# A change to a kernel

A Trainium2 kernel in raw Bass. Each change is traced through the code before it is run; then its result is given, and at the end why.

## The inputs

From the reference program:

~~~python
D_MODEL = 2048
BATCH = 1
SEQ = 256
DEPTH = 2
CHUNK = 64
Q_BLOCK = 128
HEAD_DIM = 128
EPS = 1e-6
A_HEADS = 6
A_DIM = A_HEADS * HEAD_DIM
B_HEADS = 6
B_Q_LORA = 512
B_KV_LORA = 256
B_NOPE = 128
B_ROPE = 64
B_V = 128
B_DIM = B_HEADS * B_V
ROPE_THETA = 10000.0
C_HEADS = 4
C_QK = 64
C_V = 2 * C_QK
C_DIM = C_HEADS * C_V
REL_BUCKETS = 32
REL_MAX_DIST = 128
D_MIX = A_DIM + B_DIM + C_DIM
IN_SIZES = (A_DIM, A_DIM, A_DIM, A_HEADS, A_DIM,
            B_Q_LORA, B_KV_LORA, B_ROPE, B_DIM,
            2 * C_HEADS * C_QK, 2 * C_HEADS * C_QK, C_DIM, C_DIM)
IN_OFFSETS = tuple(int(v) for v in np.cumsum(IN_SIZES)[:-1])
N_IN = int(sum(IN_SIZES))
DEPTH_2 = 1
HEAD_DIM_2 = 64
D_MIX_2 = D_MODEL
N_HEADS_A = (D_MIX_2 // 2) // HEAD_DIM_2
N_KV_A = N_HEADS_A // 4
WINDOW = 128
N_PREV_A = WINDOW // CHUNK
N_HEADS_B = (D_MIX_2 // 2) // HEAD_DIM_2
N_PREV_B = 8
REL_CLIP = 128
N_REL = 2 * REL_CLIP + 1
DA_Q = N_HEADS_A * HEAD_DIM_2
DA_KV = N_KV_A * HEAD_DIM_2
def setup_inputs(seed=0):
    out = dict(first_inputs(seed))
    for name, value in second_inputs(seed + 1).items():
        if name != "x":
            out[name + "_2"] = value
    return out
def setup_inputs(seed=0):
    import zlib
    import numpy as np
    out = dict(_drawn_inputs(seed))
    spreads = {}
    factors = {'norm_g': 3.295,
     'mla_q_norm_g': 8.0,
     'mla_kv_norm_g': 8.0,
     'lambda_q1': 4.225,
     'lambda_q2': 3.047,
     'lambda_k2': 3.991,
     'diff_subln_g': 7.998,
     'g_mix_2': 7.823,
     'sinks_a_2': 4.769,
     'rel_bias_b_2': 2.917,
     'g_out_a_2': 7.029,
     'g_out_b_2': 8.0,
     'g_ffn_2': 5.356,
     'b_router_group_2': 8.0,
     'b_router_expert_2': 6.731,
     'g_final_2': 8.435,
     'b_ada_final_2': 2.886}
    for name, (base, spread) in spreads.items():
        noise = np.random.default_rng([zlib.crc32(name.encode()), seed]).standard_normal(out[name].shape)
        drawn = base * np.exp(spread * noise) if base else spread * noise
        out[name] = __import__('jax').numpy.asarray(drawn.astype(out[name].dtype))
    for name, factor in factors.items():
        out[name] = (out[name] * factor).astype(out[name].dtype)
    return out
~~~

## The kernel

This version passes the check below. Parts that the changes do not touch are left out, as marked.

~~~python
from contextlib import ExitStack
import math
import numpy as np
import concourse.bass as bass
from concourse import mybir
F32 = mybir.dt.float32
F32R = mybir.dt.float32r
I32 = mybir.dt.int32
ALU = mybir.AluOpType
ACT = mybir.ActivationFunctionType
AX = mybir.AxisListType
P = 128
T = 256
TT = T // P
D = 2048
# ... lines 16 to 26 left out
HALF = CHUNK_ELEMS // 2
# ... lines 28 to 38 left out
    def __init__(self, before=None):
        self.order = {}
        self.before = before or {}
    def add(self, sem, event, it=0):
# ... lines 43 to 45 left out
    def at(self, sem, event, it=0, each=1):
        return each * self.order[sem][event, it]
class Chain:
    def __init__(self, eng, sem, start=0, it=0, per_iteration=0):
        self.eng, self.sem, self.n = eng, sem, 0
        self.start, self.it, self.per = start, it, per_iteration
    def link(self, ins):
        self.n += 1
        ins.then_inc(self.sem, 1)
        self.eng.wait_ge(self.sem, self.it * self.per + (self.start + self.n))
# ... lines 56 to 62 left out
def over_rms(pool, chain, sums, pair, mean, half, out):
    chain.link(pool.tensor_tensor(pair, sums[:, :, 0:2], sums[:, :, 2:4], ALU.add))
    chain.link(pool.tensor_tensor(mean, pair[:, :, 0], pair[:, :, 1], ALU.add))
    chain.link(pool.tensor_scalar(mean, mean, 1.0 / D, EPS, ALU.mult, ALU.add))
    return pool.tensor_tensor(out, mean, half, ALU.pow)
# ... lines 68 to 76 left out
def constants():
    i = np.arange(P)
    c0 = np.zeros((P, 3 * P + 1), np.float32)
# ... lines 80 to 89 left out
    half = 32
# ... lines 91 to 355 left out
def first_block(nc, whole, ctx, d, x, ssq_x, ssq_g, c0, mod):
# ... lines 357 to 442 left out
    sem = {}
# ... lines 444 to 446 left out
        sem[name] = whole.enter_context(nc.semaphore(f"b1_{name}"))
    def sb(name, shape, dt=F32):
        return ctx.enter_context(nc.sbuf_tensor(f"s1_{name}", shape, dt))
# ... lines 450 to 465 left out
    ssq_pair = sb("ssq_pair", [P, TT, 2])
    ssq = sb("ssq", [P, 8])
    rstd = sb("rstd", [P, 8])
    half = sb("half", [P, 8])
# ... lines 470 to 542 left out
    def x_done(eng, l):
# ... lines 544 to 568 left out
    def _(sp):
# ... lines 570 to 578 left out
        sp.dma_start(c0[:, :], d["c0"]).then_inc(sem["x_in0"], 16)
# ... lines 580 to 588 left out
        for n, (what, g) in enumerate(stream):
# ... lines 590 to 595 left out
            if (what, g) == ("w", (DEPTH - 1) * n_pieces + piece_at[("out", 2, 0)]):
                full(sp, ("value", "C", 3), DEPTH - 1)
                sp.dma_start(g_row[0], d["first_g"][:, 0:1536].to_broadcast([P, 1536])).then_inc(sem["consts"], 16)
                sp.dma_start(g_row[1], d["first_g"][:, 1536:D].to_broadcast([P, D - 1536])).then_inc(sem["consts"], 16)
# ... lines 600 to 609 left out
    def _(pool):
        pool.memset(half[:, :], -0.5).then_inc(sem["pool_chain"], 1)
        pool.wait_ge(sem["pool_chain"], 1)
        chain = Chain(pool, sem["pool_chain"], 1)
        for l in range(DEPTH):
            pool.wait_ge(sem["squared"], at("squared", (3, 1), l))
# ... lines 616 to 621 left out
            pool.tensor_tensor(rstd[:, 0:2], ssq[:, 0:2], half[:, 0:2], ALU.pow).then_inc(sem["rstd"], 1)
# ... lines 623 to 630 left out
            pool.tensor_tensor(rstd[:, 2:6], ssq[:, 2:6], half[:, 2:6], ALU.pow).then_inc(sem["rstd"], 1)
# ... lines 632 to 637 left out
            ins.then_inc(sem["bias"], 1)
    @block.scalar
    def _(act):
        act.preload_act_table_set(ACT_SET)
        act.wait_ge(sem["par_in"], 32)
        act.activation(c_col[:, 1, :], c_col[:, 0, :], ACT.Exp, scale=-1.0).then_inc(sem["setup_act"], 1)
        def split_head(g):
            ring = slot["w", g]
            act.wait_ge(sem[f"raw{ring}"], at(f"raw{ring}", ("w", g), 0, 16))
            for part in range(2):
                half_split_before(act, g, part)
                cols = slice(part * HALF, (part + 1) * HALF)
# ... lines 650 to 652 left out
        if True:
            chain = Chain(act, sem["act_chain"])
            for l, s in flat:
# ... lines 656 to 667 left out
                elif kind == "squares":
                    n = s[1]
                    for t in range(TT):
                        if l:
                            freed(act, ("out", n, t), l - 1)
                        if (n, t) != (0, 0):
                            act.wait_ge(sem["squared"], at("squared", (n, t), l) - 1)
                        act.activation(junk[:, 0:512], x[:, t, n * 512:(n + 1) * 512], ACT.Square,
                                       accum_out=ssq_x[:, t, n:n + 1]).then_inc(sem["squared"], 1)
                elif kind == "gained":
                    n = s[1]
                    for t in range(TT):
                        ev = ("gained", n, t)
                        act.wait_ge(sem["gained"], at("gained", (n, t), l))
                        act.wait_ge(sem["squared"], at("squared", ev, l) - 1)
                        act.activation(junk[:, 0:512], x[:, t, n * 512:(n + 1) * 512], ACT.Square,
                                       accum_out=ssq_g[:, t, n:n + 1]).then_inc(sem["squared"], 1)
                elif kind == "turn_x":
# ... lines 686 to 689 left out
                    for k in range(2):
                        f = 4 * n + k
                        ins = act.activation(mixed[:, f, :], ps[:, k * T:(k + 1) * T], ACT.Copy,
                                             scale=par_of("norm_g", l, f, f + 1))
# ... lines 694 to 707 left out
                elif kind == "piece":
# ... lines 709 to 713 left out
                    if what == "tok" and s[4] == 3:
                        b = s[3]
                        for t in range(TT):
# ... lines 717 to 723 left out
                            if (b, t) == (0, 0):
                                act.wait_ge(sem["squared"], at("squared", (3, 1), l))
                                act.wait_ge(sem["rstd"], at("rstd", "x", l))
# ... lines 727 to 741 left out
                    elif what == "low":
                        for u in range(4):
# ... lines 744 to 747 left out
                            for dst, src, scale in low_tiles(n):
                                where = nope_q[:, dst, :] if dst < 6 else nope_k[:, dst - 6, :] if dst < 12 \
                                    else rope[:, dst - 12, :]
                                ins = act.activation(where, ps[:, src * T:(src + 1) * T], ACT.Copy,
                                                     scale=bscale if scale else 1.0)
# ... lines 753 to 759 left out
                elif kind == "gate":
# ... lines 761 to 768 left out
                    act.activation(gs, gs, ACT.Exp, scale=-1.0).then_inc(sem["sigmoid"], 1)
# ... lines 770 to 780 left out
                elif kind == "forget":
                    act.wait_ge(sem["f_abs"], at("f_abs", 0, l))
                    chain.link(act.activation(f_row(3), f_row(2), ACT.Exp, scale=-1.0))
                    act.activation(f_row(4), f_row(3), ACT.Ln, bias=1.0).then_inc(sem["f_ln"], 1)
                elif kind == "cum_head":
                    act.wait_ge(sem["cum"], at("cum", 0, l))
                    act.wait_ge(sem["cum_zero"], 1)
                    for cols, keys in cum_parts:
                        ins = act.activation(cum_both[f_rows, cols], ncum[f_rows, keys], ACT.Copy)
                    ins.then_inc(sem["cum_head"], 1)
                elif kind == "score":
# ... lines 792 to 794 left out
                    act.activation(s_buf[:, sl, 0:P], s_buf[:, sl, 0:P], ACT.Exp, bias=stat[:, sl, 2:3],
                                   accum_out=stat[:, sl, 4:5])
                    act.activation(s_buf[:, sl, P:384], s_buf[:, sl, P:384], ACT.Exp, bias=stat[:, sl, 3:4],
# ... lines 798 to 805 left out
                elif kind == "subnorm":
                    ps = full(act, s, l)
                    act.activation(o_c[:, 2, :], ps[:, 0:T], ACT.Ln, bias=eps, scale=1.0 / P)\
                       .then_inc(free_sem(s, l), 1)
                    freed(act, s, l)
                    act.activation(o_c[:, 2, :], o_c[:, 2, :], ACT.Exp, scale=-0.5).then_inc(sem["orstd"], 1)
# ... lines 812 to 821 left out
            x_done(act, DEPTH - 1)
    @block.tensor
    def _(pe):
# ... lines 825 to 829 left out
        if True:
            for l, s in flat:
# ... lines 832 to 858 left out
                elif kind == "piece":
# ... lines 860 to 913 left out
                    elif what == "lowv":
                        halves.second(None)
                        for u in range(4):
# ... lines 917 to 919 left out
                            for k in range(2):
                                cols = slice(k * 768 + half_no * 384, k * 768 + half_no * 384 + 384)
                                tok = slice(t * P, (t + 1) * P)
                                ins = three(ps[:, 0:384], low_head[:, 4 + k, tok], low_tail[:, 4 + k, tok],
                                            wh[:, cols], wt[:, cols], k == 0, k == 1)
# ... lines 925 to 950 left out
                elif kind == "score":
# ... lines 952 to 968 left out
                    for t, out, n_keys in ((0, slice(0, P), P), (1, slice(P, 384), T)):
                        for m, (q, k) in enumerate(pairs):
# ... lines 971 to 1008 left out
            x_done(pe, DEPTH - 1)
    @block.vector
    def _(dve):
        chain = Chain(dve, sem["dve_chain"])
# ... lines 1013 to 1020 left out
        def split_tail(g):
            l, i = divmod(g, n_pieces)
            for part in range(2):
                dve.wait_ge(sem["head_split"], at("head_split", (i, part), l))
                half_split_before(dve, g, part)
                cols = slice(part * HALF, (part + 1) * HALF)
                dve.tensor_tensor(w_tail[:, g % SPLITS, cols], raw[:, slot["w", g], cols],
                                  w_head[:, g % SPLITS, cols].bitcast(F32), ALU.subtract)\
                   .then_inc(sem["tail_split"], 1)
        if True:
            for l, s in flat:
# ... lines 1032 to 1040 left out
                elif kind == "rel_out":
                    dve.wait_ge(sem["consts"], 16 * CONST_LOADS)
                    for m in range(DEPTH):
                        for j in range(2):
                            ins = dve.tensor_tensor_reduce(
                                out=lam_junk[:, 64 * (2 * m + j):64 * (2 * m + j + 1)],
                                in0=lam_in[:, m, 128 * j:128 * j + 64],
                                in1=lam_in[:, m, 128 * j + 64:128 * j + 128], scale=1.0, scalar=0.0,
# ... lines 1049 to 1072 left out
                elif kind == "gained":
# ... lines 1074 to 1076 left out
                    for t in range(TT):
                        dve.wait_ge(sem["squared"], at("squared", (n, t), l))
                        xs = x[:, t, n * 512:(n + 1) * 512]
                        dve.tensor_tensor(xs, xs, g_cols, ALU.mult).then_inc(sem["gained"], 1)
                elif kind == "x_diag":
                    dve.wait_ge(sem["rstd"], at("rstd", "x", l))
                    for t in range(TT):
                        ins = dve.tensor_scalar(diag[:, t, :], ident, rstd[:, t:t + 1], None, ALU.mult)
# ... lines 1085 to 1128 left out
                elif kind == "ada":
# ... lines 1130 to 1138 left out
                    dve.tensor_tensor_reduce(out=raw[:, ring, :], in0=raw[:, ring, :], in1=c_row[:, :], scale=1.0,
# ... lines 1140 to 1150 left out
                elif kind == "low_stats":
                    dve.wait_ge(sem["rstd"], at("rstd", "low", l))
                    full(dve, ("x_rows",), l)
                    for m in range(4):
                        ins = dve.tensor_scalar(diag[:, m, :], ident, rstd[:, 2 + m:3 + m], None, ALU.mult)
# ... lines 1156 to 1162 left out
                elif kind == "forget":
                    freed(dve, ("feat", "kr", 0), l)
                    if l == 0:
                        dve.tensor_tensor(head_of[both_rows, :], ident[both_rows, f_rows], ident[both_rows, tail_rows],
                                          ALU.add)
                        dve.tensor_scalar(cum_both[both_rows, :], c0[both_rows, 0:384], 0.0, None, ALU.mult)\
                           .then_inc(sem["cum_zero"], 1)
                    bias = par_of("b_forget", l)[f_rows, :]
                    dve.tensor_scalar(f_row(1), kr[f_rows, :], bias, 0.0, ALU.add, ALU.min)
                    chain.link(dve.tensor_scalar(f_row(0), kr[f_rows, :], bias, None, ALU.add))
# ... lines 1173 to 1179 left out
                elif kind == "cum_tail":
                    dve.wait_ge(sem["cum_head"], at("cum_head", 0, l))
                    for cols, keys in cum_parts:
                        ins = dve.tensor_tensor(cum_both[tail_rows, cols], ncum[f_rows, keys],
                                                cum_both[f_rows, cols].bitcast(F32), ALU.subtract)
                    ins.then_inc(sem["decay"], 1)
                elif kind == "rope":
# ... lines 1187 to 1190 left out
                    rows = slice(0, 64 if j == 3 else P)
                    src = kr[rows, :] if j == 3 else rope[:, j, :]
                    dve.tensor_tensor(o_c[rows, 0, :], ps[rows, 0:T], sin[rows, :], ALU.mult)\
                       .then_inc(free_sem(s, l), 1)
                    chain.link(dve.tensor_tensor(o_c[rows, 1, :], src, cos[rows, :], ALU.mult))
                    if j == 3:
                        dve.tensor_tensor(rope[64:P, 3, :], o_c[rows, 0, :], o_c[rows, 1, :], ALU.add)
                    dve.tensor_tensor(rope[rows, j, :], o_c[rows, 0, :], o_c[rows, 1, :], ALU.add)\
                       .then_inc(sem["roped"], 1)
                elif kind == "score":
# ... lines 1201 to 1206 left out
                    bias = {"A": fox_mask, "B": chunk_mask, "C": c_bias[:, h % 4, :]}[name]
                    if s[1:] == ("C", 0, 0):
                        dve.wait_ge(sem["bias"], 1)
                    ps = full(dve, s, l)
                    dve.memset(carrier[:, 0:1], 0.0)
                    dve.tensor_tensor_reduce(out=s_buf[:, sl, 0:P], in0=ps[:, 0:P], in1=bias[:, P:T], scale=1.0,
                                             scalar=LOWEST, op0=ALU.add, op1=ALU.max,
                                             accum_out=stat[:, sl, 0:1])
                    dve.tensor_tensor_reduce(out=s_buf[:, sl, P:384], in0=ps[:, P:384], in1=bias, scale=1.0,
# ... lines 1216 to 1272 left out
            x_done(dve, DEPTH - 1)
# ... lines 1274 to 1283 left out
def second_schedule():
# ... lines 1285 to 1308 left out
    last = next(n for n, s in enumerate(steps) if s[0] == "piece" and s[1] == last_feature)
# ... lines 1310 to 1318 left out
def second_attention(nc, whole, ctx, d, x, ssq_all, c0, mod, mod_dram, shared, first_slot, first_arrived, ring_sems,
# ... lines 1320 to 1327 left out
    score_no = {s[1:]: n for n, s in enumerate(scores)}
    turn_no = {s[1:]: n for n, s in enumerate(turns)}
# ... lines 1330 to 1369 left out
        for part in range(2):
# ... lines 1371 to 1376 left out
    for name in ("rstd", "diag", "affine", "bias", "gate_row"):
# ... lines 1378 to 1381 left out
    for s in steps:
# ... lines 1383 to 1388 left out
        elif kind == "x_rstd":
            tally.add("rstd", "x")
# ... lines 1391 to 1397 left out
        elif kind == "piece" and s[2] == "out" and s[4] == 3:
            for t in range(TT):
                tally.add("x_added", (s[3], t))
    at = tally.at
    sem = {name: ring_sems[name] if name in ring_sems else whole.enter_context(nc.semaphore(f"b2_{name}"))
           for name in list(tally.order) + ["dve_chain", "pool_chain", "consts", "first_normed", "rel_in", "mod_rows",
                                            "router_in", "router_w", "router_part", "x_squared"]}
    def sb(name, shape, dt=F32):
        return ctx.enter_context(nc.sbuf_tensor(f"s2_{name}", shape, dt))
# ... lines 1407 to 1415 left out
    ssq_pair = sb("ssq_pair", [P, 2 * TT, 2])
    ssq_x = ssq_all[:, TT:2 * TT, :]
    ssq = sb("ssq", [P, 4])
    rstd = sb("rstd", [P, 4])
    half = sb("half", [P, 4])
    gain = sb("gain", [P, 16])
    gate_row = sb("gate_row", [P, D])
# ... lines 1423 to 1437 left out
    ident, ones, eps = c0[:, 0:P], c0[:, P:2 * P], c0[:, 3 * P:3 * P + 1]
# ... lines 1439 to 1446 left out
    shift, scale = mod[:, 0, :], mod[:, 1, :]
# ... lines 1448 to 1480 left out
    def _(sp):
        for dst, src in ((par[:, :], d["par2"]), (c2, d["c2"])):
            sp.dma_start(dst, src).then_inc(sem["consts"], 16)
        for i in range(n_pieces):
# ... lines 1485 to 1487 left out
            if pieces[i][2:] == ("feat", "kb", 2):
                sp.wait_ge(sem["shifted"], at("shifted", ("A", 7, 1)))
                sp.wait_ge(sem["bias"], 1)
                sp.dma_start(early[:, 0:N_LATE], d["late"]).then_inc(sem["router_in"], 16)
            if i == RAW:
# ... lines 1493 to 1500 left out
                sp.dma_start(gate_row[:, :], mod_dram[2:3, :].to_broadcast([P, D]))\
                    .then_inc(sem["gate_row"], 16)
        full(sp, ("onorm", "B"))
        for half in range(2):
# ... lines 1505 to 1507 left out
    def _(pool):
        pool.memset(half[:, :], -0.5).then_inc(sem["pool_chain"], 1)
        chain = Chain(pool, sem["pool_chain"], 1)
        chain.link(pool.tensor_tensor(ssq_pair[:, :, :], ssq_all[:, :, 0:2], ssq_all[:, :, 2:4], ALU.add))
        chain.link(pool.tensor_tensor(ssq[:, 0:4], ssq_pair[:, :, 0], ssq_pair[:, :, 1], ALU.add))
        pool.tensor_scalar(ssq[:, 0:2], ssq[:, 0:2], 1.0 / D, None, ALU.mult)
        chain.link(pool.tensor_scalar(ssq[:, 2:4], ssq[:, 2:4], 1.0 / D, EPS, ALU.mult, ALU.add))
        chain.link(pool.tensor_scalar(ssq_pair[:, 0:2, 0], ssq[:, 2:4], EPS, None, ALU.mult))
        chain.link(pool.tensor_tensor(ssq[:, 0:2], ssq[:, 0:2], ssq_pair[:, 0:2, 0], ALU.add))
        pool.tensor_tensor(rstd[:, :], ssq[:, :], half[:, :], ALU.pow).then_inc(sem["rstd"], 1)
# ... lines 1518 to 1521 left out
        ins.then_inc(sem["bias"], 1)
        pool.wait_ge(sem["x_squared"], 1)
        over_rms(pool, chain, ssq_x, ssq_pair[:, 0:TT, :], ssq[:, 2:4], half[:, 2:4], shared["rstd3"][:, :])\
            .then_inc(sem["rstd"], 1)
    @block.scalar
    def _(act):
# ... lines 1528 to 1530 left out
        def split_head(i):
            act.wait_ge(sem[f"raw{i % RAW}"], at(f"raw{i % RAW}", i, 0, 16))
            for part in range(2):
                half_split_before(act, i, part)
                cols = slice(part * HALF, (part + 1) * HALF)
                act.activation(w_head[:, i % SPLITS, cols], raw[:, i % RAW, cols], ACT.Copy)\
                   .then_inc(sem["head_split"], 1)
        for s in steps:
            kind = s[0]
            if kind == "norm":
                split_head(0)
                act.wait_ge(sem["affine"], 1)
                for j in range(8):
                    if j % 2 == 0:
                        ps = full(act, ("norm", j))
                        for k in range(2):
                            f = 2 * j + k
                            ins = act.activation(mixed[:, f, :], ps[:, k * T:(k + 1) * T], ACT.Identity,
                                                 scale=gain[:, f:f + 1], bias=shift[:, f:f + 1])
# ... lines 1550 to 1553 left out
            elif kind == "piece":
# ... lines 1555 to 1558 left out
                if s[2:] == ("tok", 0, 0):
                    full(act, ("norm", 7))
                    act.wait_ge(sem["rstd"], at("rstd", 0))
                    for t in range(TT):
                        act.activation(x[:, t, :], x[:, t, :], ACT.Copy, scale=rstd[:, 2 + t:3 + t])\
# ... lines 1564 to 1574 left out
                elif what == "feat":
# ... lines 1576 to 1582 left out
                    act.activation(dst, ps[:, 0:T], ACT.Copy,
                                   scale=0.125 if name[0] == "q" else 1.0).then_inc(free_sem(ev), 1)
            elif kind == "score":
# ... lines 1586 to 1588 left out
                if name == "A":
# ... lines 1590 to 1594 left out
                    act.activation(slope_bias[:, sl, :], band, ACT.Copy, scale=-slope).then_inc(sem["slope"], 1)
                act.wait_ge(sem["shifted"], at("shifted", s[1:]))
                act.activation(s_buf[:, sl, 0:P], s_buf[:, sl, 0:P], ACT.Exp, bias=stat[:, sl, 2:3],
                               accum_out=stat[:, sl, 4:5])
                if name == "A":
                    act.activation(stat[:, sl, 0:2], stat[:, sl, 2:4], ACT.Exp,
                                   bias=sinks[:, 2 * t + j:2 * t + j + 1])
                act.activation(s_buf[:, sl, P:384], s_buf[:, sl, P:384], ACT.Exp, bias=stat[:, sl, 3:4],
# ... lines 1603 to 1614 left out
            elif kind == "onorm":
# ... lines 1616 to 1623 left out
                act.activation(o_rstd[:, :], ps[:, 0:T], ACT.Ln, bias=eps, scale=1.0 / 1024)\
                   .then_inc(free_sem(s), 1)
                freed(act, s)
                act.activation(o_rstd[:, :], o_rstd[:, :], ACT.Exp, scale=-0.5).then_inc(sem["orstd"], 1)
            elif kind == "squares":
# ... lines 1629 to 1631 left out
                for t in range(TT):
                    act.wait_ge(sem["x_added"], at("x_added", (n, t)))
                    ins = act.activation(mixed[:, 4 * n + 2 * t:4 * n + 2 * t + 2, :].rearrange("p k c -> p (k c)"),
                                         x[:, t, n * 512:(n + 1) * 512], ACT.Square, accum_out=ssq_x[:, t, n:n + 1])
# ... lines 1636 to 1653 left out
    def _(pe):
# ... lines 1655 to 1659 left out
        for s in steps:
# ... lines 1661 to 1731 left out
            elif kind == "value":
# ... lines 1733 to 1738 left out
                for j in range(2):
                    head = second_head(t, j) // 4 if name == "A" else 4 + 2 * t + j
                    cols = slice(64 * head, 64 * head + 64)
                    rows = slice(64 * j, 64 * j + 64)
                    p = p_t[:, turn_no[(name, t, j)] % 4, :]
                    pe.matmul(ps[rows, 0:T], v[:, 0, cols], p[:, 0:T], start=True, stop=False,
                              skip_group_check=True)
                    ins = pe.matmul(ps[rows, P:T], v[:, 1, cols], p[:, T:384], start=False, stop=True,
# ... lines 1747 to 1758 left out
            elif kind == "turn_x":
                n = s[1]
                for t in range(TT):
                    pe.wait_ge(sem["x_added"], at("x_added", (n, t)))
# ... lines 1763 to 1787 left out
    def _(dve):
        chain = Chain(dve, sem["dve_chain"])
        def split_tail(i):
            for part in range(2):
                dve.wait_ge(sem["head_split"], at("head_split", (i, part)))
                half_split_before(dve, i, part)
                cols = slice(part * HALF, (part + 1) * HALF)
                dve.tensor_tensor(w_tail[:, i % SPLITS, cols], raw[:, i % RAW, cols],
                                  w_head[:, i % SPLITS, cols].bitcast(F32), ALU.subtract)\
                   .then_inc(sem["tail_split"], 1)
        for s in steps:
            kind = s[0]
            if kind == "norm":
                dve.wait_ge(sem["consts"], 32)
                dve.scalar_tensor_tensor(out=gain[:, :], in0=scale, scalar=1.0, in1=g_mix, op0=ALU.add,
                                         op1=ALU.mult).then_inc(sem["affine"], 1)
                dve.wait_ge(sem["affine"], 1)
                dve.wait_ge(sem["rstd"], at("rstd", 0))
                for t in range(TT):
                    ins = dve.tensor_scalar(diag[:, t, :], ident, rstd[:, t:t + 1], None, ALU.mult)
# ... lines 1808 to 1822 left out
            elif kind == "piece":
# ... lines 1824 to 1827 left out
                if what == "out" and s[4] == 3:
# ... lines 1829 to 1831 left out
                    for t in range(TT):
                        ps = full(dve, ("out", n, t))
                        if n:
                            dve.wait_ge(sem["x_added"], at("x_added", (n - 1, t)))
                        cols = slice(n * 512, (n + 1) * 512)
                        dve.tensor_tensor(gated[:, t, :], ps[:, :], gate_row[:, cols], ALU.mult)\
                           .then_inc(free_sem(("out", n, t)), 1)
                        freed(dve, ("out", n, t))
                        dve.tensor_tensor(x[:, t, cols], x[:, t, cols], gated[:, t, :], ALU.add)\
                           .then_inc(sem["x_added"], 1)
            elif kind == "score":
# ... lines 1843 to 1847 left out
                if name == "A":
                    dve.wait_ge(sem["slope"], a + 1)
                    bias = slope_bias[:, sl, :]
                else:
                    if (t, j) == (0, 0):
                        dve.wait_ge(sem["bias"], 1)
                    bias = rel[:, 2 * t + j, :]
                ps = full(dve, s)
                dve.tensor_tensor_reduce(out=s_buf[:, sl, 0:P], in0=ps[:, 0:P], in1=bias[:, P:T], scale=1.0,
                                         scalar=LOWEST, op0=ALU.add, op1=ALU.max, accum_out=stat[:, sl, 0:1])
                dve.tensor_tensor_reduce(out=s_buf[:, sl, P:384], in0=ps[:, P:384], in1=bias, scale=1.0,
# ... lines 1859 to 1885 left out
            elif kind == "router_weights":
                dve.wait_ge(sem["router_in"], 16)
                dve.scalar_tensor_tensor(out=shared["gain3"][:, :], in0=mod[:, 4, :], scalar=1.0, in1=g_ffn,
                                         op0=ALU.add, op1=ALU.mult).then_inc(sem["affine"], 1)
                w_s = w_shift.rearrange("p (k e) -> p k e", k=KT)
                chain.link(dve.tensor_tensor(w_s, w_r, repeated(mod[:, 3, :], 36), ALU.mult))
                dve.tensor_reduce(s_part, w_shift.rearrange("p (k e) -> p e k", k=KT), AX.X, ALU.add)\
                   .then_inc(sem["router_part"], 1)
                dve.wait_ge(sem["affine"], 2)
# ... lines 1895 to 1903 left out
            elif kind == "x_rstd":
                dve.wait_ge(sem["rstd"], at("rstd", "x"))
# ... lines 1906 to 1915 left out
                sl = slice(4 * g, 4 * g + 4)
                dve.tensor_tensor(h_tail[:, sl, :], mixed[:, sl, :], h_head[:, sl, :].bitcast(F32),
                                  ALU.subtract).then_inc(sem["m_tail"], 1)
GROUPS, PER_GROUP, EXPERTS, D_EXPERT = 4, 8, 32, 512
FT = D_EXPERT // P
PICKED = 2 * T
WINDOW = 64
CROWD = WINDOW
SLOTS = PICKED + WINDOW
PIECES_E = 3
USED_E = PIECES_E * 2
TAIL_AT = {1: 1, 3: 2, 7: 3}
PART_BANKS = ((0, 1, 2, 3), (6, 7, 4, 5))
# ... lines 1929 to 1935 stand in the diff
    second_slot = sb("second_slot", [P, QUARTERS, CHUNK_ELEMS])
    third_slot = sb("third_slot", [P, QUARTERS, CHUNK_ELEMS])
    picked = sb("picked", [P, KT, SLOTS])
    pick = sb("pick", [P, TT, PICKED], F32R)
    weigh = sb("weigh", [P, TT, SLOTS])
    window = sb("window", [P, KT, WINDOW])
    places = sb("places", [P, PICKED])[:, :]
    diag = sb("diag", [P, 2, P])
    ssq_pair = sb("ssq_pair", [P, TT, 2])
    ssq = sb("ssq", [P, 4])
    rstd = sb("rstd", [P, 4])
    half = sb("half", [P, 4])
# ... lines 1948 to 1953 left out
    most = sb("most", [P, 1])
# ... lines 1955 to 1969 left out
    ident, ones = c0[:, 0:P], c0[:, P:2 * P]
# ... lines 1971 to 1979 left out
    dense_acc = picked_flat[:, 0:TT * D].rearrange("p (t n) -> p t n", t=TT)
    dense_act = picked_flat[:, TT * D:TT * D + 2 * FT * T].rearrange("p (a n) -> p a n", a=2)
    rows, scratch = first_slot, third_slot
# ... lines 1983 to 1988 left out
    def arrival(eng, seq, half, turns_before=0):
# ... lines 1990 to 1996 left out
    def _(sp):
# ... lines 1998 to 2006 left out
        with sp.If(crowded(sp)):
            with sp.Fori(0, EXPERTS - 1) as e:
                sp.wait_ge(sem["y_scaled"], e * 2 + 2)
# ... lines 2010 to 2012 left out
            sp.wait_ge(sem["y_scaled"], 2 * EXPERTS)
            sp.dma_start(rows[:, 0, :], mod_dram[5:6, :].to_broadcast([P, D])).then_inc(sem["dense_gate"], 16)
# ... lines 2015 to 2034 left out
                        sp.wait_ge(sem["used"], 2 * (seq - SLOTS_E) + half + 1)
                        load_half(sp, e, c, half, seq % SLOTS_E)
            sp.wait_ge(sem["used"], USED_E * (EXPERTS - 1))
        for n, row in ((2, mod_dram[7:8, :]), (1, mod_dram[6:7, :])):
            sp.dma_start(rows[:, n, :], row.to_broadcast([P, D])).then_inc(sem["rows"], 16)
        for n in range(2 * TT):
            t, cols = n // 2, slice((n % 2) * 1024, (n % 2 + 1) * 1024)
            sp.wait_ge(sem["out_ready"], n + 1)
            sp.dma_start(out[t * P:(t + 1) * P, cols], scratch[:, 2 + t, cols]).then_inc(sem["stored"], 16)
        sp.wait_ge(sem["stored"], 16 * 2 * TT)
    @block.gpsimd
    def _(pool):
# ... lines 2047 to 2056 stand in the diff
        def squares(t, n):
            cols = slice(n * 512, (n + 1) * 512)
            return act.activation(scratch[:, t, cols], x[:, t, cols], ACT.Square, accum_out=ssq_x[:, t, n:n + 1])
        for t in range(TT):
            act.activation(x_parts[:, :, 0, t, :], x[:, t, :].rearrange("p (q n) -> p q n", q=QUARTERS), ACT.Copy,
                           scale=rstd3[:, t:t + 1]).then_inc(sem["x_head"], 1)
        act.wait_ge(sem["exp_in"], 1)
        act.activation(r[:, 3, 0:8], r[:, 2, 0:8], ACT.Exp).then_inc(sem["exp"], 1)
        act.wait_ge(sem["exp_in"], 2)
        act.activation(rs[:, 5, :], rs[:, 4, :], ACT.Exp).then_inc(sem["exp"], 1)
        act.wait_ge(sem["picks"], 1)
        many = crowded(act)
        for m in range(0, KT, 2):
            act.wait_ge(sem["gathered"], m + 1)
            act.activation(picked[:, m, 0:PICKED], psum[:, m % 4, :], ACT.Identity,
                           scale=gain[:, m:m + 1], bias=shift[:, m:m + 1]).then_inc(sem["read_a"], 1)
        with act.If(many):
            with act.Fori(0, EXPERTS) as e:
                act.wait_ge(sem["turned"], e + 1)
                act.activation(dense_act[:, 0, :].rearrange("p (b n) -> p b n", b=2), psum[:, 0:2, :],
                               ACT.Exp, scale=-1.0).then_inc(sem["gate_exp"], 1)
            act.wait_ge(sem["part"], 8)
# ... lines 2079 to 2081 left out
            ins.then_inc(sem["squared"], 1)
        with act.Else():
            with act.Fori(0, EXPERTS) as e:
                act.wait_ge(sem["used"], e * USED_E + 2)
                act.activation(hidden[:, 0, :], psum[:, 0, 0:T], ACT.Exp, scale=-1.0)\
                   .then_inc(sem["gate_exp"], 1)
                act.wait_ge(sem["turned"], e * 2 + 1)
                act.activation(weigh_t[:, :], psum[:, 2, 0:T], ACT.Copy, scale=own[:, bass.ds(e, 1)])\
                   .then_inc(sem["weights_t"], 1)
                act.wait_ge(sem["turned"], e * 2 + 2)
                act.activation(hidden_t[:, :, :].rearrange("p a c -> p (a c)"), psum[:, 3, 0:2 * P], ACT.Copy)\
                   .then_inc(sem["hidden_t"], 1)
            for t in range(TT):
                for n in range(4):
                    if n % 2 == 0:
# ... lines 2097 to 2102 stand in the diff
        m = [r[:, 9, 32 * t:32 * t + 32] for t in range(TT)]
        for t in range(TT):
            pe.matmul(psum[:, 5, 0:32], ones, m[t], start=t == 0, stop=t == 1)
        for t in range(TT):
            pe.matmul(psum[0:32, 5, 32:160], m[t], ones, start=t == 0, stop=t == 1)
        pe.matmul(psum[:, 5, 160:192], strict, m[0], start=True, stop=True)
        pe.matmul(psum[:, 5, 192:224], ones, m[0], start=True, stop=False)
        pe.matmul(psum[:, 5, 192:224], strict, m[1], start=False, stop=True).then_inc(sem["sums"], 1)
        pe.wait_ge(sem["sums_read"], 1)
        pe.matmul(psum[:, 4, 0:33], counts_t[:, :], strict_e, start=True, stop=True).then_inc(sem["starts"], 1)
        few = most_tokens(pe) <= CROWD
        pe.wait_ge(sem["picks"], 1)
# ... lines 2115 to 2127 left out
        with pe.If(few):
            with pe.Fori(0, EXPERTS // 4) as four:
                for j in range(4):
# ... lines 2131 to 2168 left out
                    pe.wait_ge(sem["weights_t"], of(1, 1))
                    for t in range(TT):
                        for n in (0, 2, 1, 3):
                            if t == 0 and n < 2:
                                pe.wait_ge(sem["y_scaled"], of(2, n + 1))
# ... lines 2174 to 2177 left out
                                ins.then_inc(sem["part"], 1)
                    pe.wait_ge(sem["x_added"], of(4, 2))
        with pe.Else():
# ... lines 2181 to 2187 left out
            with pe.Fori(0, EXPERTS) as e:
# ... lines 2189 to 2199 left out
                for t in range(TT):
                    pe.wait_ge(sem["x_added"], e * 2 + (t + 2))
# ... lines 2202 to 2205 left out
                    ins.then_inc(sem["y_scaled"], 1)
    @block.vector
    def _(dve):
        chain = Chain(dve, sem["dve_chain"])
        link = chain.link
        def x_tails(t, c):
            dve.wait_ge(sem["x_head"], t + 1)
            cols = slice(512 * c, 512 * c + 512)
            dve.scalar_tensor_tensor(out=x_parts[:, c, 1, t, :], in0=x[:, t, cols], scalar=rstd3[:, t:t + 1],
# ... lines 2215 to 2218 left out
        def first_largest(values, w, best, cand, found):
            link(dve.tensor_reduce(best, values, AX.X, ALU.max))
# ... lines 2221 to 2223 left out
            link(dve.tensor_reduce(rs[:, 11, :], cand, AX.X, ALU.min))
# ... lines 2225 to 2237 left out
        link(dve.tensor_reduce(rs[:, 3, :], r3(3, 4), AX.X, ALU.add))
# ... lines 2239 to 2250 left out
        link(dve.tensor_reduce(most[:, :], psum[:, 5, 0:32], AX.X, ALU.max))
        link(dve.tensor_copy(most_i[:, :], most[:, :]))
# ... lines 2253 to 2262 left out
        for n in range(2):
            link(dve.tensor_tensor(r[:, 4, :], r[:, 6 + n, :], r[:, 8, :], ALU.mult))
            link(dve.tensor_reduce(rs[:, 9 + n, :], r3(4), AX.X, ALU.add))
# ... lines 2266 to 2287 left out
        with dve.If(many):
            dve.wait_ge(sem["window"], 2)
            dve.wait_ge(sem["pool_chain"], 3)
# ... lines 2291 to 2298 left out
            dve.memset(picked_flat[:, 0:TT * D], 0.0).then_inc(sem["x_added"], 2)
            dve.wait_ge(sem["x_added"], 2)
            d_e = dense_act[:, 0, :].rearrange("p (b n) -> p b n", b=2)
            d_a = dense_act[:, 1, :].rearrange("p (b n) -> p b n", b=2)
            with dve.Fori(0, EXPERTS) as e:
                loop = Chain(dve, sem["dve_chain"], chain.n, e, 3)
# ... lines 2305 to 2309 left out
                for t in range(TT):
                    dve.wait_ge(sem["y_scaled"], e * 2 + (t + 1))
                    acc = dense_acc[:, t, :].rearrange("p (n c) -> p n c", n=4)
                    dve.scalar_tensor_tensor(out=acc, in0=psum[:, 4:8, :],
                                             scalar=r[:, 11, bass.ds(e + 32 * t, 1)],
                                             in1=acc, op0=ALU.mult, op1=ALU.add).then_inc(sem["x_added"], 1)
            dve.wait_ge(sem["dense_gate"], 16)
            dve.wait_ge(sem["x_added"], 2 + 2 * EXPERTS)
            for n in range(8):
                t, c = n // 4, slice((n % 4) * 512, (n % 4 + 1) * 512)
                link_dense = Chain(dve, sem["dve_chain"], chain.n + 3 * EXPERTS + n)
                link_dense.link(dve.tensor_tensor(dense_acc[:, t, c], dense_acc[:, t, c], rows[:, 0, c], ALU.mult))
                dve.tensor_tensor(x[:, t, c], x[:, t, c], dense_acc[:, t, c], ALU.add).then_inc(sem["part"], 1)
            dve.wait_ge(sem["part"], 8)
        with dve.Else():
            dve.wait_ge(sem["pool_chain"], 3)
# ... lines 2326 to 2337 left out
            with dve.Fori(0, EXPERTS) as e:
                loop = Chain(dve, sem["dve_chain"], chain.n, e, 3)
# ... lines 2340 to 2349 left out
                for b in range(2):
                    if b == 0:
                        dve.wait_ge(sem["y_half"], e + 1)
                    else:
                        dve.wait_ge(sem["used"], e * USED_E + USED_E)
                    dve.tensor_tensor(y[:, b, :], psum[:, 4 + b, :], gate_row[:, b, :], ALU.mult)\
                       .then_inc(sem["y_scaled"], 1)
                dve.tensor_copy(weigh_w2, twice(weigh[:, :, bass.ds(start, WINDOW)]))
                for t in range(TT):
                    for h in range(2):
                        dve.wait_ge(sem["part"], e * 4 + (2 * t + h + 1))
                        bank = PART_BANKS[t][2 * h]
# ... lines 2362 to 2374 stand in the diff
    r = lambda a, n: np.arange(a, a + n)
    qa, ka, va, qb, kb, vb = 0, 1024, 1280, 1536, 2560, 3584
    wi = w_in.reshape(KT, P, -1).transpose(1, 0, 2)
    pieces = second_schedule()
    pieces = [s[2:] for s in pieces if s[0] == "piece"]
    rows = np.concatenate([r(64 * second_head(t, j), 64) for t in range(8) for j in range(2)] + [r(1024, 1024)])
    w_o = w_out[rows].reshape(KT, P, D)
    out = np.empty((len(pieces), P, CHUNK_ELEMS), np.float32)
    for n, s in enumerate(pieces):
        if s[0] == "va":
            out[n].reshape(P, 8, 256)[:] = wi[:, 8 * s[1]:8 * s[1] + 8, va:va + 256]
        elif s[0] == "tok":
# ... lines 2387 to 2390 left out
        else:
            t = s[2]
            cols = {"qa": np.concatenate([r(qa + 64 * second_head(t, j), 64) for j in range(2)]),
                    "ka": r(ka + P * (t % 2), P), "qb": r(qb + P * t, P), "kb": r(kb + P * t, P)}[s[1]]
            out[n].reshape(P, KT, P)[:] = wi[:, :, cols]
    return out, rows
def kernel(**inputs):
# ... lines 2398 to 2400 left out
    c0, c1, onehot, band, chunk = constants()
    w2, rows = second_weights(a["w_in_2"][0], a["w_out_2"][0])
    heads = [second_head(t, j) for t in range(8) for j in range(2)]
    g_out = np.concatenate([a["g_out_a_2"][0], a["g_out_b_2"][0]])[rows]
# ... lines 2405 to 2417 left out
    w_ada = np.concatenate([a["w_ada_2"][0].T, a["w_ada_final_2"].T]).reshape(8 * KT, P, D)
# ... lines 2419 to 2422 left out
    arrays = {
        "x": a["x"][0], "c0": c0, "c1": c1, "rel_onehot": onehot, "rel_bias": a["rel_bias"],
# ... lines 2425 to 2433 left out
        "w_down": a["w_down_2"].reshape(EXPERTS, FT, P, D).transpose(0, 2, 1, 3).reshape(EXPERTS, P, FT * D),
# ... lines 2435 to 2439 left out
    out = nc.dram_tensor("out", (T, D), F32, kind="ExternalOutput").ap()
    build(nc, d, out)
    result = run_bass_kernel_spmd(nc, [arrays], core_ids=[0])
    return result.results[0]["out"].reshape(1, T, D)
def build(nc, d, out):
    with ExitStack() as ctx:
        x = ctx.enter_context(nc.sbuf_tensor("x_tokens", [P, TT, D], F32))
        ssq_all = ctx.enter_context(nc.sbuf_tensor("ssq_x", [P, 2 * TT, 4], F32))
        ssq_g, ssq_x = ssq_all[:, 0:TT, :], ssq_all[:, TT:2 * TT, :]
        c0 = ctx.enter_context(nc.sbuf_tensor("c0_sb", [P, 3 * P + 1], F32))
        mod = ctx.enter_context(nc.sbuf_tensor("mod", [P, 8, KT], F32))
        mod_dram = nc.dram_tensor("mod_rows", [8, D], F32, kind="Internal").ap()
        with ExitStack() as part:
            ring_sems, ring_counts = first_block(nc, ctx, part, d, x, ssq_x, ssq_g, c0, mod)
# ... lines 2454 to 2456 left out
        first_slot = ctx.enter_context(nc.sbuf_tensor("first_slot", [P, QUARTERS, CHUNK_ELEMS], F32))
        arrived = [[ctx.enter_context(nc.semaphore(f"b3_arrived{slot}_{half}")) for half in range(2)]
                   for slot in range(SLOTS_E)]
        with ExitStack() as part:
            second_attention(nc, ctx, part, d, x, ssq_all, c0, mod, mod_dram, shared, first_slot, arrived[0],
                             ring_sems, ring_counts)
        with ExitStack() as part:
            experts(nc, ctx, part, d, x, ssq_x, c0, mod, mod_dram, out, shared, first_slot, arrived)
~~~

## The check

Each version is built for the chip and then run in the instruction-level simulator with its race detector on. The run must end, and the outputs must be finite and agree with the reference within bounds. A version can fail by a data race, a semaphore race, a deadlock, NaN or inf, wrong values, a read of memory that it has not written, or a refusal by the build. The simulator fills memory that was never written with NaN and refuses most reads of bytes that still belong to an earlier tile.

## Change 1, to the kernel above

~~~diff
--- before.py
+++ after.py
@@ -1929,7 +1929,7 @@
 def experts(nc, whole, ctx, d, x, ssq_x, c0, mod, mod_dram, out, shared, first_slot, arrived):
     sem_names = ["consts", "squared", "rstd", "affine", "read_a", "read_v", "dense_row", "dense_h", "exp_in", "exp", "pairs", "sums", "sums_read", "starts", "x_head", "x_tail", "picks",
                  "gathered", "window", "used", "gate_exp", "hidden", "turned", "hidden_t", "y_half",
-                 "weights_t", "y_scaled", "part", "x_added", "out_ready", "stored", "rows", "dense_gate", "dve_chain", "pool_chain"]
+                 "weights_t", "y_scaled", "part", "x_added", "out_ready", "stored", "rows", "dense_gate", "x_done", "last_affine", "mean", "dve_chain", "pool_chain"]
     sem = {n: whole.enter_context(nc.semaphore(f"b3_{n}")) for n in sem_names}
     def sb(name, shape, dt=F32):
         return ctx.enter_context(nc.sbuf_tensor(f"s3_{name}", shape, dt))
@@ -2047,10 +2047,10 @@
         pool.memset(half[:, :], -0.5).then_inc(sem["pool_chain"], 1)
         pool.memset(picked[:, :, PICKED:SLOTS], 0.0).then_inc(sem["pool_chain"], 1)
         pool.memset(weigh[:, :, PICKED:SLOTS], 0.0).then_inc(sem["pool_chain"], 1)
-        chain = Chain(pool, sem["pool_chain"], 3)
-        pool.wait_ge(sem["squared"], 1)
-        over_rms(pool, chain, ssq_x, ssq_pair[:, :, :], ssq[:, 2:4], half[:, 2:4], rstd[:, 2:4])\
-            .then_inc(sem["rstd"], 1)
+        pool.wait_ge(sem["rows"], 32)
+        pool.wait_ge(sem["x_done"], 1)
+        pool.tensor_tensor(scratch[:, 3, 1024:D], x[:, 1, 1024:D], rows[:, 2, 1024:D], ALU.mult)\
+            .then_inc(sem["last_affine"], 1)
     @block.scalar
     def _(act):
         act.preload_act_table_set(ACT_SET)
@@ -2097,6 +2097,11 @@
                         act.wait_ge(sem["x_added"], 4 * (EXPERTS - 1) + (2 * t + n // 2 + 1))
                     ins = squares(t, n)
             ins.then_inc(sem["squared"], 1)
+        act.wait_ge(sem["mean"], 1)
+        act.activation(rstd[:, 0:2], ssq[:, 0:TT], ACT.Ln, bias=c0[:, 3 * P:3 * P + 1], scale=1.0 / D)\
+           .then_inc(sem["rstd"], 1)
+        act.wait_ge(sem["rstd"], 1)
+        act.activation(rstd[:, 2:4], rstd[:, 0:2], ACT.Exp, scale=-0.5).then_inc(sem["rstd"], 1)
     @block.tensor
     def _(pe):
         pe.wait_ge(sem["pairs"], 1)
@@ -2362,13 +2367,20 @@
                         xs = x[:, t, 1024 * h:1024 * h + 1024].rearrange("p (b n) -> p b n", b=2)
                         dve.tensor_tensor(xs, psum[:, bank:bank + 2, :], xs, ALU.add).then_inc(sem["x_added"], 1)
             dve.wait_ge(sem["x_added"], 4 * EXPERTS)
+        dve.tensor_copy(most[:, :], ssq[:, 2:3]).then_inc(sem["x_done"], 1)
         dve.wait_ge(sem["rows"], 32)
         chunks = [(n // 2, slice((n % 2) * 1024, (n % 2 + 1) * 1024)) for n in range(2 * TT)]
-        for t, cols in chunks:
+        for n, (t, cols) in enumerate(chunks[:3]):
+            if n == 2:
+                dve.wait_ge(sem["squared"], 1)
+                dve.tensor_reduce(ssq[:, 0:TT], ssq_x[:, :, :], AX.X, ALU.add).then_inc(sem["mean"], 1)
             dve.tensor_tensor(scratch[:, 2 + t, cols], x[:, t, cols], rows[:, 2, cols], ALU.mult).then_inc(sem["affine"], 1)
-        dve.wait_ge(sem["rstd"], 1)
+        dve.wait_ge(sem["rstd"], 2)
         for n, (t, cols) in enumerate(chunks):
-            dve.wait_ge(sem["affine"], n + 1)
+            if n < 3:
+                dve.wait_ge(sem["affine"], n + 1)
+            else:
+                dve.wait_ge(sem["last_affine"], 1)
             dve.scalar_tensor_tensor(out=scratch[:, 2 + t, cols], in0=scratch[:, 2 + t, cols], scalar=rstd[:, 2 + t:3 + t],
                                      in1=rows[:, 1, cols], op0=ALU.mult, op1=ALU.add).then_inc(sem["out_ready"], 1)
 def second_weights(w_in, w_out):
~~~

### Trace

1. The hunks, in the diff's order.
 - Semaphore list: adds `x_done`, `last_affine` and `mean` for the third part.
 - Pool: drops `chain`, the wait on `squared` and `over_rms` (which wrote `ssq_pair`, `ssq[:, 2:4]` and `rstd[:, 2:4]`). Adds waits on `rows` and `x_done`, and a product into `scratch[:, 3, 1024:D]` that raises `last_affine`.
 - ScalarE tail: waits `mean`, takes Ln from `ssq[:, 0:TT]` into `rstd[:, 0:2]`, then Exp into `rstd[:, 2:4]`. Each raises `rstd`.
 - VectorE tail: copies `ssq[:, 2:3]` into `most` and raises `x_done`. Three chunks instead of four, a `tensor_reduce` of `ssq_x` into `ssq[:, 0:TT]` that raises `mean`, and changed waits in the closing loop.

2. Pool, removed block. `over_rms` raised `pool_chain` three times through `chain.link` and `rstd` once. The printed waits on the other side are `dve.wait_ge(sem["pool_chain"], 3)` in both branches. Three memsets, `half`, the tail of `picked` and the tail of `weigh`, still raise it to 3, so those waits are met. No printed wait asks for 4 or more. `half` is now written and unread, which is harmless.

3. Pool, added product. Does it read `rows[:, 2, 1024:D]` before it arrives? SP loads `for n, row in ((2, ...), (1, ...))`, each adding 16 to `rows`. Only the full 32 satisfies `pool.wait_ge(sem["rows"], 32)`, so both loads have landed and no partial count can pass. All operands are in SBUF, which GpSimd may reach.

4. Is `x[:, 1, 1024:D]` final by then? `x_done` is raised by a VectorE copy issued after the branches. In the few branch each trip raises `x_added` four times, and `dve.wait_ge(sem["x_added"], 4 * EXPERTS)` asks for 128: trip 0 ends at 4, trip 15 at 64, trip 31 at 128. In the many branch `dve.wait_ge(sem["part"], 8)` covers eight additions. Every write of `x` is complete before the copy, so Pool's read is ordered. ScalarE's squares only read `x`.

5. Does Pool's write to `scratch[:, 3, 1024:D]` meet another access? Squares use `scratch[:, t, cols]` with t = 0 or 1. VectorE's first three chunks are n=0 (row 2, columns 0:1024), n=1 (row 2, 1024:2048) and n=2 (row 3, 0:1024). Pool alone has row 3, 1024:2048. In the closing loop n=3 waits `last_affine` 1 before reading and overwriting it. The store waits `out_ready` 4. `scratch` is `third_slot`, an expert weight slot; the old fourth product wrote the same bytes from VectorE after the same end-of-experts waits, and `x_done` carries that point to Pool. Ordered.

6. ScalarE tail. `act.wait_ge(sem["mean"], 1)` is met by the `tensor_reduce`, whose input [P, 2, 4] reduces along X to [P, 2], matching `ssq[:, 0:TT]`. The reduction itself waits `squared` 1, raised on the last square. The Trainium skill calls the ScalarE queue strict FIFO but does not make issue alone a data fence; the increment sits on the last of the chain of squares, and the removed Pool reader relied on the same increment. The data it protects and the awaited count are unchanged, and the activations share one engine's in-order pipeline, so no new exposure arises there. Ln uses `c0[:, 3 * P:3 * P + 1]`, the 385th column of a 385-wide tensor, in bounds and loaded in the first part. It gives ln(sum/D + eps); after the wait on `rstd` 1, Exp with -0.5 gives the inverse root. Ln and Exp both run in earlier parts too.

7. VectorE's use of `rstd`. `dve.wait_ge(sem["rstd"], 2)` needs both ScalarE increments. Pool's old increment is gone, so only Ln then Exp can reach 2, and Exp waits on Ln. No other order can satisfy it. `rstd[:, 2 + t:3 + t]` for t = 0, 1 reads columns 2 and 3, which Exp wrote.

8. Is there a cycle? VectorE at n=2 waits `squared`; ScalarE's squares wait on `x_added` or `part`, raised before VectorE reaches that wait. ScalarE then waits `mean`, raised by VectorE right after. VectorE then waits `rstd` 2 from ScalarE, and `last_affine` from Pool, which needs only `rows` and `x_done`. SP issues `rows` before its `out_ready` waits, and nothing new blocks it. No loop.

9. The closing waits on `affine`: n = 0, 1, 2 ask for 1, 2, 3, and three increments are made. The fourth would never come, and n=3 no longer asks for it. Counts agree.

10. The copy: `dve.tensor_copy(most[:, :], ssq[:, 2:3])`. The destination `most` was read by `link(dve.tensor_copy(most_i[:, :], most[:, :]))`, which the chain waits on, so overwriting it is safe. Who writes the source? `ssq` here is `sb("ssq", [P, 4])` of the third part, that is `s3_ssq`. In the version before, columns 2 and 3 were written only by `over_rms(..., ssq[:, 2:4], ...)`, the `mean` argument. That call is deleted.

11. Could another line fill column 2? The new `tensor_reduce` writes `ssq[:, 0:TT]`, which is columns 0 and 1, and comes after the copy. The Pool memsets go to `half`, `picked` and `weigh`. ScalarE's accumulators go to `ssq_x`, a slice of `ssq_all`, another tensor. The second part's `ssq` is `s2_ssq`, a different allocation released with its `ExitStack`. Some third-part lines are left out, but no printed line writes column 2, and the old code used these columns only for the final mean.

12. What do the bytes hold? Either nothing was written there, so NaN, or leftovers from a tensor of an earlier part whose space was reused. Both are reads the check refuses. The value itself goes only to `most`, which nothing later prints a use of, so outputs would not be spoilt; the fault lies in the read. Should the simulator see the leftovers as written bytes, the copy would act as a harmless marker.

13. Semaphore total: three more names; the Trainium skill gives 256 per core, and the total cannot be formed from the printed lines. No SBUF tensor is added.

14. Weighing. Counts, orderings and arithmetic of the new tail close. The one open fault is the source of the marker copy, `ssq[:, 2:3]`, whose only printed writer was removed. It is met on every schedule and in both branches, before any output is stored. The forecast is a refused read of unwritten or stale memory, with the remaining doubt being leftover bytes that count as written.

Verdict before the run: it reads memory that it has not written, or goes out of bounds (chance of passing: 30 in 100).

### Result

The version read memory that it had not written, or went out of bounds.

~~~text
RuntimeError: Attempt to read data for sbuf tensor s3_ssq (id: 80) accessed memory that's potentially conflicting with
  - s2_h_head (line 1406, 
~~~

## Trying a fix

Steps 10 to 12 found this fault. The message's `s3_ssq` (id 80) is the source `ssq[:, 2:3]` of the `x_done` copy, and `s2_h_head`, line 1406, names an earlier tensor still owning those bytes. The printed message is cut there. The marker needs no source.

~~~diff
--- before.py
+++ after.py
@@ -2368,5 +2368,5 @@
                         dve.tensor_tensor(xs, psum[:, bank:bank + 2, :], xs, ALU.add).then_inc(sem["x_added"], 1)
             dve.wait_ge(sem["x_added"], 4 * EXPERTS)
-        dve.tensor_copy(most[:, :], ssq[:, 2:3]).then_inc(sem["x_done"], 1)
+        dve.memset(most[:, :], 0.0).then_inc(sem["x_done"], 1)
         dve.wait_ge(sem["rows"], 32)
         chunks = [(n // 2, slice((n % 2) * 1024, (n % 2 + 1) * 1024)) for n in range(2 * TT)]
~~~

A memset reads nothing, so the refused read goes. It stays behind the waits on `x_added` or `part` and still raises `x_done` once, so Pool's product keeps its order. The earlier printed accesses of `most` are linked; a left-out reader on another engine is a small risk. The new tail behind it, with Ln and Exp on ScalarE, has not yet been run to the end, but its counts and shapes close. Chance of passing: 90 in 100.

The patched version passed the check.

The run confirms that the marker needs only its `x_done` increment, and that the rest of the change passes with it; no hunk was run alone, and the patched version was not run on a chip. The patch cures the fault: the unfilled source is no longer read. It adds no wait and gives up no part of the change. The forecast named a left-out reader of `most` as a risk; the check met none. The printed lines show no other place to mend.

## Why change 1 failed

The rule that decides the case is the stated check: most reads of bytes that still belong to an earlier tile are refused, this copy's among them, whatever becomes of the value. Before the change the marker copy did not exist, and `over_rms` wrote `ssq[:, 2:4]` as its `mean` argument before reading it back.

By the code, a chip's outputs would not be harmed by this read (not run): the copied value goes only to `most`, which no printed line reads afterwards.

The trace in hindsight. The forecast was right, and by the real cause: the deciding steps 10 and 11 hold. The recounts hold as well: `x_added` reaches 4, 64 and 128 after trips 0, 15 and 31; `pool_chain` reaches 3; `affine` has three increments.

Step 12 left two cases open, never-written bytes or leftovers; the message points to leftovers of an earlier tensor. Its last doubt, that leftovers might count as written, is settled against it. The word "only", in step 10 of the writers and in step 11 of the old uses of these columns, rested on partly unprinted code. Step 6's in-order-pipeline argument for the earlier squares was a guess, though the patched version keeps that arrangement and passes. No second fault showed.

To carry over. When a change deletes the computation that filled a scratch tensor, check every added read of that tensor, even one whose value is thrown away and serves only to carry a semaphore increment: some remaining line must write those exact columns first.
